# A change to a kernel

A Trainium2 kernel in raw Bass. Each change is traced through the code before it is run; then its result is given, and at the end why.

## The inputs

From the reference program:

~~~python
D_MODEL = 1024
BATCH = 1
SEQ = 256
DEPTH = 2
N_A_LAYERS = DEPTH // 2
N_B_LAYERS = DEPTH - N_A_LAYERS
N_DENSE = (DEPTH + 1) // 2
N_MOE = DEPTH // 2
D_RNN = D_MODEL
N_LRU_BLOCKS = 8
LRU_BW = D_RNN // N_LRU_BLOCKS
CONV_W = 4
LRU_C = 8.0
N_HEADS = 16
HEAD_DIM = 64
D_ATTN = N_HEADS * HEAD_DIM
Q_BLOCK = 128
D_FF = 2816
N_EXPERTS = 8
TOP_K = 2
D_EXP = 3584
EPS = 1e-6
kernel_name = "yoco_rglru_fox_moe_hybrid"
_drawn_inputs = setup_inputs
def setup_inputs(seed: int = 0) -> dict:
    key = jax.random.key(seed)
    ks = jax.random.split(key, 24)
    f32 = jnp.float32
    def nrm(k, shape, fan_in):
        return jax.random.normal(k, shape, f32) * (fan_in ** -0.5)
    x = jax.random.normal(ks[0], (BATCH, SEQ, D_MODEL), f32)
    norm_g = 1.0 + 0.02 * jax.random.normal(ks[1], (DEPTH, 2, D_MODEL), f32)
    lru_w_in = nrm(ks[2], (N_A_LAYERS, D_MODEL, 2 * D_RNN), D_MODEL)
    lru_conv_w = nrm(ks[3], (N_A_LAYERS, CONV_W, D_RNN), CONV_W)
    lru_conv_b = 0.02 * jax.random.normal(ks[4], (N_A_LAYERS, D_RNN), f32)
    lru_gate_w = nrm(ks[5], (N_A_LAYERS, 2, N_LRU_BLOCKS, LRU_BW, LRU_BW), LRU_BW)
    lru_gate_b = 0.1 * jax.random.normal(ks[6], (N_A_LAYERS, 2, D_RNN), f32)
    u = jax.random.uniform(ks[7], (N_A_LAYERS, D_RNN), f32, minval=0.9, maxval=0.999)
    s = u ** (1.0 / LRU_C)
    lru_lambda = jnp.log(s) - jnp.log1p(-s)
    lru_w_out = nrm(ks[8], (N_A_LAYERS, D_RNN, D_MODEL), D_RNN)
    kv_norm_g = 1.0 + 0.02 * jax.random.normal(ks[9], (D_MODEL,), f32)
    w_kvf = nrm(ks[10], (D_MODEL, 2 * D_ATTN + N_HEADS), D_MODEL)
    b_f = 3.0 + 0.5 * jax.random.normal(ks[11], (N_HEADS,), f32)
    fox_w_qg = nrm(ks[12], (N_B_LAYERS, D_MODEL, 2 * D_ATTN), D_MODEL)
    fox_w_o = nrm(ks[13], (N_B_LAYERS, D_ATTN, D_MODEL), D_ATTN)
    mlp_w_gu = nrm(ks[14], (N_DENSE, D_MODEL, 2 * D_FF), D_MODEL)
    mlp_w_down = nrm(ks[15], (N_DENSE, D_FF, D_MODEL), D_FF)
    moe_router = nrm(ks[16], (N_MOE, D_MODEL, N_EXPERTS), D_MODEL)
    moe_w_gu = nrm(ks[17], (N_MOE, N_EXPERTS, D_MODEL, 2 * D_EXP), D_MODEL)
    moe_w_down = nrm(ks[18], (N_MOE, N_EXPERTS, D_EXP, D_MODEL), D_EXP)
    final_norm_g = 1.0 + 0.02 * jax.random.normal(ks[19], (D_MODEL,), f32)
    return {"x": x, "norm_g": norm_g, "lru_w_in": lru_w_in, "lru_conv_w": lru_conv_w,
            "lru_conv_b": lru_conv_b, "lru_gate_w": lru_gate_w, "lru_gate_b": lru_gate_b,
            "lru_lambda": lru_lambda, "lru_w_out": lru_w_out, "kv_norm_g": kv_norm_g,
            "w_kvf": w_kvf, "b_f": b_f, "fox_w_qg": fox_w_qg, "fox_w_o": fox_w_o,
            "mlp_w_gu": mlp_w_gu, "mlp_w_down": mlp_w_down, "moe_router": moe_router,
            "moe_w_gu": moe_w_gu, "moe_w_down": moe_w_down, "final_norm_g": final_norm_g}
def setup_inputs(seed=0):
    import zlib
    import numpy as np
    out = dict(_drawn_inputs(seed))
    spreads = {}
    factors = {'kv_norm_g': 3.728, 'final_norm_g': 2.83}
    for name, (base, spread) in spreads.items():
        noise = np.random.default_rng([zlib.crc32(name.encode()), seed]).standard_normal(out[name].shape)
        drawn = base * np.exp(spread * noise) if base else spread * noise
        out[name] = __import__('jax').numpy.asarray(drawn.astype(out[name].dtype))
    for name, factor in factors.items():
        out[name] = (out[name] * factor).astype(out[name].dtype)
    return out
~~~

## The kernel

This version passes the check below. Parts that the changes do not touch are left out, as marked.

~~~python
from contextlib import ExitStack
import concourse.bass as bass
from concourse import mybir
P = 128
D = 1024
T = 256
NT = T // P
KD = D // P
NHEADS = 16
HD = D // NHEADS
D_FF = 2816
D_EXP = 3584
NE = 8
EPS = 1e-6
# ... lines 15 to 17 left out
UW = 2048
RAW = 6
SPL = 3
LEAD = SPL - 1
HALF = D // 2
PS = 4
NPH = NHEADS // 2
# ... lines 25 to 32 stand in the diff
NPAIR = 4
WIDE = 1024
# ... lines 35 to 45 left out
R_NORM, R_KVN, R_CB, R_CW, R_GB, R_LAM, R_END = 0, 32, 40, 48, 80, 96, 104
def yoco_kernel(nc, x_in, norm_g, lru_w_in, lru_conv_w, lru_conv_b, lru_gate_w, lru_gate_b, lru_lambda,
                lru_w_out, kv_norm_g, w_kvf, b_f, fox_w_qg, fox_w_o, mlp_w_gu, mlp_w_down,
                moe_router, moe_w_gu, moe_w_down, final_norm_g, out):
    f32, f32r, bf16, i32 = mybir.dt.float32, mybir.dt.float32r, mybir.dt.bfloat16, mybir.dt.int32
    ALU, ACT, AX = mybir.AluOpType, mybir.ActivationFunctionType, mybir.AxisListType
    ctx = ExitStack()
    with ctx:
        def sb(name, shape, dt=f32, into=ctx):
            return into.enter_context(nc.sbuf_tensor(name, shape, dt))
        def sem(name):
            return ctx.enter_context(nc.semaphore(name))
        raw = sb("raw", [P, RAW, UW])
        w_hi = sb("w_hi", [P, SPL, UW], f32r)
        w_lo = sb("w_lo", [P, SPL, UW], f32r)
        act_hi = sb("act_hi", [P, KD, T], f32r)
        act_lo = sb("act_lo", [P, KD, T], f32r)
        alt_hi = sb("alt_hi", [P, KD, T], f32r)
        alt_lo = sb("alt_lo", [P, KD, T], f32r)
        x = sb("x", [P, NT, D])
        xs = sb("xs", [P, NT, D])
        ident = sb("ident", [P, P])
        ones = sb("ones", [P, T])
        upto = sb("upto", [P, P])
        before = sb("before", [P, P])
# ... lines 71 to 73 left out
        cols = sb("cols", [P, R_END])
# ... lines 75 to 79 left out
        bf_col = sb("bf_col", [NHEADS, 1])
        head_1 = sb("head_1", [P, NHEADS])
        ss = sb("ss", [P, 4, NT])
        msq = sb("msq", [P, 4, NT])
        rstd = sb("rstd", [P, 4, NT])
        neghalf = sb("neghalf", [P, NT])
# ... lines 86 to 120 left out
            k_T = sb("k_T", [P, KD, T], f32, att)
            q_T = sb("q_T", [P, KD, T], f32, att)
            v_sb = sb("v_sb", [P, NT, D], f32, att)
            f_s = sb("f_s", [NHEADS, 8, T], f32, att)
            c_neg = sb("c_neg", [P, T], f32r, att)
            c_sel = sb("c_sel", [P, NPH, P], f32r, att)
# ... lines 127 to 131 left out
            hid_hi = sb("hid_hi", [P, 2, 512], f32r, ffn)
            hid_lo = sb("hid_lo", [P, 2, 512], f32r, ffn)
            silu = sb("silu", [P, WIDE], f32, ffn)
            hid = sb("hid", [P, WIDE], f32, ffn)
# ... lines 136 to 143 left out
        banks2 = [ctx.enter_context(nc.psum_tensor(f"bank{2 * i}_{2 * i + 1}", [P, WIDE], f32)) for i in range(4)]
# ... lines 145 to 149 left out
        bank = [banks2[i // 2][:, (i % 2) * 512:(i % 2 + 1) * 512] for i in range(8)]
# ... lines 151 to 153 left out
        hi_done, lo_done, unit_used = sem("hi_done"), sem("lo_done"), sem("unit_used")
        x0_loaded, x1_loaded, rows_loaded, bf_loaded, gatew_loaded = (sem(n) for n in ("x0_loaded", "x1_loaded", "rows_loaded", "bf_loaded", "gatew_loaded"))
        first_hi, first_lo, rstd0_ready, msq0_ready = sem("first_hi"), sem("first_lo"), sem("rstd0_ready"), sem("msq0_ready")
        smallw_loaded, gfin_loaded, stored = (sem(n) for n in ("smallw_loaded", "gfin_loaded", "stored"))
        blank, consts = sem("blank"), sem("consts")
        rows_T, cols_ready = sem("rows_T"), sem("cols_ready")
# ... lines 160 to 165 stand in the diff
        sig_done, loga_ready, decay_done, bx_done, sqrt_done, gelu_done = (sem(n) for n in ("sig_done", "loga_ready", "decay_done", "bx_done", "sqrt_done", "gelu_done"))
        yl_ready, alt_hi_done, alt_lo_done, x_added = (sem(n) for n in ("yl_ready", "alt_hi_done", "alt_lo_done", "x_added"))
        silu_done, h_done, hid_hi_done, hid_lo_done = (sem(n) for n in ("silu_done", "h_done", "hid_hi_done", "hid_lo_done"))
        f_done, f_abs, f_exp, c_blank, c_ready, c_hi_done, c_lo_done, c_sel_ready = (sem(n) for n in ("f_done", "f_abs", "f_exp", "c_blank", "c_ready", "c_hi_done", "c_lo_done", "c_sel_ready"))
        k_ready, v_ready, q_ready, tg_ready = (sem(n) for n in ("k_ready", "v_ready", "q_ready", "tg_ready"))
# ... lines 171 to 183 left out
        def square(w, col_half, k_half):
            return w.rearrange("(k p) n -> p k n", p=P)[:, 4 * k_half:4 * k_half + 4, HALF * col_half:HALF * col_half + HALF]
        w_in, w_out, w_gu, w_dn = lru_w_in[0], lru_w_out[0], mlp_w_gu[0], mlp_w_down[0]
        w_qg, w_o = fox_w_qg[0], fox_w_o[0]
        dn_v = w_dn.rearrange("(k p) n -> p k n", p=P)
# ... lines 189 to 201 left out
        def _(sp):
            def load(u, n, width, src):
                if not (isinstance(n, int) and u + RAW * n < RAW):
                    sp.wait_ge(lo_done, units(u, n) - RAW + 1)
                dst = raw[:, u % RAW, :].rearrange("p (k n) -> p k n", n=width)
                sp.dma_start(dst, src).then_inc(raw_full[u % RAW], 16)
# ... lines 208 to 217 left out
            with sp.Fori(0, (PAIRS - 1) // 2) as i:
                for m in range(2):
                    u = U_FF + 2 + 3 * m
# ... lines 221 to 231 stand in the diff
                load(U_O + c, 0, HALF, square(w_o, c % 2, c // 2))
# ... lines 233 to 258 left out
        def _(pool):
# ... lines 260 to 271 left out
            g.affine_select(out=before[:], in_=ones[:, 0:P], compare_op=ALU.is_ge, fill=0.0, base=-1,
# ... lines 273 to 284 stand in the diff
                g.tensor_scalar(msq[:, 0, t:t + 1], ss[:, 0, t:t + 1], 1.0 / D, EPS, ALU.mult, ALU.add).then_inc(msq0_ready, 1)
                pool.wait_ge(msq0_ready, t + 1)
                g.tensor_tensor(rstd[:, 0, t:t + 1], msq[:, 0, t:t + 1], neghalf[:, 0:1], ALU.pow).then_inc(ready, 1)
# ... lines 288 to 298 stand in the diff
            pool.dma_start(gmoe_bc[:], norm_g[1, 1].partition_broadcast(P)).then_inc(gmoe_loaded, 16)
# ... lines 300 to 321 left out
            g.tensor_tensor(zeros[:, 0:2], neghalf[:], neghalf[:], ALU.add).then_inc(y_most_stored, 1)
            pool.wait_ge(y_most_stored, 1)
            for t in range(NT):
# ... lines 325 to 331 stand in the diff
            def split_hi(u, n=0):
                act.wait_ge(raw_full[u % RAW], raw_count(u, n))
                if not (isinstance(n, int) and u + RAW * n < SPL):
                    act.wait_ge(unit_used, units(u, n) - SPL + 1)
# ... lines 336 to 350 stand in the diff
                             (R_CW, lru_conv_w[0].rearrange("w (c p) -> (w c) p", p=P)),
# ... lines 352 to 355 left out
            squares(0)
            act.wait_ge(raw_full[0], raw_count(0, 0))
# ... lines 358 to 364 stand in the diff
            def last_tap(u):
                act.wait_ge(unit_used, u + 1)
# ... lines 367 to 427 left out
            a.activation(wf_hi[:], wf_raw[:], ACT.Copy).then_inc(small_hi, 1)
# ... lines 429 to 488 stand in the diff
                    act.wait_ge(pv_done, i)
                a.activation(prob_T[:], banks2[1][:].rearrange("p (e n) -> p e n", e=2)[:, :, 0:3 * P], ACT.Copy).then_inc(pt_ready, 1)
# ... lines 491 to 611 left out
        def _(dve):
            v = nc.vector
            chain = [0]
            def link(ins):
                chain[0] += 1
                ins.then_inc(link_v, 1)
                dve.wait_ge(link_v, chain[0])
            def split_lo(u, n=0):
                dve.wait_ge(hi_done, units(u, n) + 1)
                v.tensor_tensor(w_lo[:, u % SPL, :], raw[:, u % RAW, :], w_hi[:, u % SPL, :].bitcast(f32),
                                ALU.subtract).then_inc(lo_done, 1)
# ... lines 623 to 639 stand in the diff
                link(v.tensor_tensor(s(3), s(2), s(4), ALU.mult))
                link(v.tensor_tensor(s(4), s(3), s(3), ALU.mult))
            def log1p_series(s, powers):
                for n in powers:
                    if n == 15:
                        link(v.tensor_scalar(s(5), s(4), 1.0 / n, None, ALU.mult))
                    else:
                        link(v.scalar_tensor_tensor(out=s(5), in0=s(5), scalar=1.0 / n, in1=s(4), op0=ALU.add, op1=ALU.mult))
            def log_sigmoid(s, z_min, out_scale, out):
# ... lines 649 to 659 stand in the diff
            link(v.tensor_copy(cols[:], bank[7][:, 0:R_END]))
            lam = cols[:, R_LAM:R_LAM + KD]
# ... lines 662 to 665 left out
            for t, ready in enumerate((rstd0_ready, rstd_ready)):
                dve.wait_ge(ready, 1)
# ... lines 668 to 677 stand in the diff
                part = slice(2 * c, 2 * c + 2)
                dve.wait_ge(gelu_done, c + 1)
                v.tensor_tensor(gelu[:, part, :], gelu[:, part, :], rc[:, part, :], ALU.mult).then_inc(yl_ready, 1)
            def gated_lo(c):
                part = slice(2 * c, 2 * c + 2)
# ... lines 683 to 756 left out
            v.tensor_tensor(wf_lo[:], wf_raw[:], wf_hi[:].bitcast(f32), ALU.subtract).then_inc(small_lo, 1)
            router_gain = cols[:, R_NORM + 3 * KD:R_NORM + 4 * KD].rearrange("p (c o) -> p c o", o=1)
            v.tensor_tensor(rt_g[:], rt_raw[:], router_gain.to_broadcast([P, KD, NE]), ALU.mult).then_inc(small_lo, 1)
# ... lines 760 to 831 stand in the diff
                    dve.wait_ge(pt_done, i - 1)
# ... lines 833 to 838 left out
            def norms(i):
# ... lines 840 to 842 left out
                for e in range(2):
# ... lines 844 to 852 stand in the diff
                                       op0=ALU.mult, op1=ALU.add, accum_out=ms3[:, 1, t:t + 1]).then_inc(sq3_dve, 1)
# ... lines 854 to 1029 left out
            for half in range(2):
                for t in range(NT):
                    w = slice(HALF * half, HALF * half + HALF)
                    dve.wait_ge(scattered, 2 * half + t + 1)
                    last = v.scalar_tensor_tensor(out=x[:, t, w], in0=bank[2 * t + half], scalar=gate_l[:, t:t + 1], in1=x[:, t, w],
                                                  op0=ALU.mult, op1=ALU.add)
                    if half:
# ... lines 1037 to 1043 stand in the diff
                                       op0=ALU.mult, op1=ALU.mult).then_inc(out_ready, 1)
        @block.tensor
        def _(pe):
            t_ = nc.tensor
            def mm3(dst, l_hi, l_lo, r_hi, r_lo, start, stop):
                t_.matmul(dst, l_lo, r_hi, start=start, stop=False)
                t_.matmul(dst, l_hi, r_lo, start=False, stop=False)
                return t_.matmul(dst, l_hi, r_hi, start=False, stop=stop)
            def unit_ready(u, n=0):
                pe.wait_ge(lo_done, units(u, n) + 1)
            def stationary_unit(u, n, a_hi, a_lo, dst, first_count=None, between=None):
                if u == 0:
                    pe.wait_ge(first_lo, 1)
                else:
                    unit_ready(u, n)
                for f in range(2):
                    if f and between:
                        between()
                    for k in range(KD):
                        if first_count is not None and f == 0:
                            pe.wait_ge(act_lo_done, first_count + k + 1)
                            if u == 0 and k == KD // 2:
                                unit_ready(u)
                        w = slice(k * 256 + f * P, k * 256 + f * P + P)
                        last = mm3(dst[:, f * T:(f + 1) * T], w_hi[:, u % SPL, w], w_lo[:, u % SPL, w],
                                   a_hi[:, k, :], a_lo[:, k, :], k == 0, k == KD - 1)
                last.then_inc(unit_used, 1)
            def moving_unit(u, a_hi, a_lo, k_half, dst, before_k=None):
                unit_ready(u)
                for k in range(4):
                    kk = 4 * k_half + k
                    if before_k:
                        before_k(kk)
                    for t in range(NT):
                        w = slice(k * 512, k * 512 + 512)
                        last = mm3(dst[t][:], a_hi[:, kk, t * P:(t + 1) * P], a_lo[:, kk, t * P:(t + 1) * P],
                                   w_hi[:, u % SPL, w], w_lo[:, u % SPL, w], kk == 0, kk == KD - 1)
                last.then_inc(unit_used, 1)
            def moving_unit_by_t(u, a_hi, a_lo, k_half, dst, half_done, before_k=None, between=None):
                unit_ready(u)
                for t in range(NT):
                    if t and between:
                        between()
                    for k in range(4):
                        kk = 4 * k_half + k
                        if before_k and t == 0:
                            before_k(kk)
                        w = slice(k * 512, k * 512 + 512)
# ... lines 1092 to 1114 stand in the diff
                if c == 0:
                    pe.wait_ge(gatew_loaded, 16)
# ... lines 1117 to 1126 left out
            for u in range(8):
                if u >= 4:
                    pe.wait_ge(xc_ready, 2 * (u - 4) + 2)
# ... lines 1130 to 1144 stand in the diff
                pe.wait_ge(hid_lo_done, p + 1)
                for k in range(2):
                    for t in range(NT):
                        h = slice(k * T + t * P, k * T + (t + 1) * P)
                        for half in range(2):
                            w = slice(k * D + half * HALF, k * D + half * HALF + HALF)
# ... lines 1151 to 1159 stand in the diff
                    u = U_FF + 3 * m - 1
                    pe.wait_ge(h_done, 2 * i + m - 1)
                    ff_gate_up(u, i, m)
                    ff_down(u + 2, i, 2 * i + m - 1, m - 1, False, False)
# ... lines 1164 to 1186 stand in the diff
            pe.wait_ge(v_ready, 4)
# ... lines 1188 to 1406 left out
~~~

## The check

Each version is built for the chip and then run in the instruction-level simulator with its race detector on. The run must end, and the outputs must be finite and agree with the reference within bounds. A version can fail by a data race, a semaphore race, a deadlock, NaN or inf, wrong values, a read of memory that it has not written, or a refusal by the build. The simulator fills memory that was never written with NaN and refuses most reads of bytes that still belong to an earlier tile.

## Change 1, to the kernel above

~~~diff
--- before.py
+++ after.py
@@ -25,8 +25,8 @@
 U_XB, U_GB, U_OUT = 0, 4, 8
 PAIRS = D_FF // (2 * P)
 U_FF = 12
-U_K = U_FF + 3 * PAIRS
-U_V, U_Q, U_G, U_O = U_K + 4, U_K + 8, U_K + 12, U_K + 16
+U_V = U_FF + 3 * PAIRS
+U_K, U_Q, U_G, U_O = U_V + 4, U_V + 8, U_V + 12, U_V + 16
 U_MOE = U_O + 4
 JU = 42
 J6 = JU // RAW
@@ -160,6 +160,7 @@
         small_hi, small_lo = sem("small_hi"), sem("small_lo")
         lam_abs, lam_exp = sem("lam_abs"), sem("lam_exp")
         sq_act, sq_dve, msq_ready, rstd_ready, xs_ready = (sem(n) for n in ("sq_act", "sq_dve", "msq_ready", "rstd_ready", "xs_ready"))
+        ms_ready, rms_ready, xs_act_ready, w_part, d_part, hT_done = (sem(n) for n in ("ms_ready", "rms_ready", "xs_act_ready", "w_part", "d_part", "hT_done"))
         norm_T, act_hi_done, act_lo_done = sem("norm_T"), sem("act_hi_done"), sem("act_lo_done")
         link_v = sem("link_v")
         tap_ready, xc_ready, gates_done, half_ready = (sem(n) for n in ("tap_ready", "xc_ready", "gates_done", "half_ready"))
@@ -221,11 +222,11 @@
                     load(u, i, 256, cols256(w_gu, 2 * i + 1 + m))
                     load(u + 1, i, 256, cols256(w_gu, 2 * i + 1 + m + PAIRS))
                     load(u + 2, i, D, dn_v[:, bass.ds(4 * i + 2 * m, 2), :])
-            load(U_K - 1, 0, D, dn_v[:, 2 * PAIRS - 2:2 * PAIRS, :])
+            load(U_V - 1, 0, D, dn_v[:, 2 * PAIRS - 2:2 * PAIRS, :])
+            for c in range(4):
+                load(U_V + c, 0, HALF, square(w_kvf[:, D:2 * D], c // 2, c % 2))
             for c in range(4):
                 load(U_K + c, 0, 256, cols256(w_kvf, c))
-            for c in range(4):
-                load(U_V + c, 0, HALF, square(w_kvf[:, D:2 * D], c // 2, c % 2))
             for c in range(8):
                 load(U_Q + c, 0, 256, cols256(w_qg, c))
             for c in range(4):
@@ -273,12 +274,10 @@
                             pattern=[[1, P]], channel_multiplier=-1).then_inc(consts, 1)
             g.affine_select(out=mask2[:, P:2 * P], in_=mask2[:, P:2 * P], compare_op=ALU.is_ge, fill=NEG, base=0,
                             pattern=[[-1, P]], channel_multiplier=1).then_inc(consts, 1)
-            def norm_scale(n):
-                pool.wait_ge(sq_act, n + 1)
-                pool.wait_ge(sq_dve, n + 1)
-                g.tensor_scalar(msq[:, n, :], ss[:, n, :], 1.0 / D, EPS, ALU.mult, ALU.add).then_inc(msq_ready, 1)
-                pool.wait_ge(msq_ready, n)
-                g.tensor_tensor(rstd[:, n, :], msq[:, n, :], neghalf[:], ALU.pow).then_inc(rstd_ready, 1)
+            def inverse_rms(n):
+                for t in range(NT):
+                    pool.wait_ge(ms_ready, 2 * (n - 1) + t + 1)
+                    g.tensor_tensor(rstd[:, n, t:t + 1], msq[:, n, t:t + 1], neghalf[:, 0:1], ALU.pow).then_inc(rms_ready, 1)
             g.memset(zeros[:], 0.0).then_inc(zeros_ready, 1)
             for t, (squared, ready) in enumerate(((sq_act, rstd0_ready), (sq_dve, rstd_ready))):
                 pool.wait_ge(squared, 1)
@@ -288,11 +287,13 @@
             pool.dma_start(wf_raw[:], w_kvf.rearrange("(k p) n -> p k n", p=P)[:, :, 2 * D:]).then_inc(smallw_loaded, 16)
             pool.dma_start(rt_raw[:], moe_router[0].rearrange("(k p) n -> p k n", p=P)).then_inc(smallw_loaded, 16)
             pool.dma_start(bf_col[:], b_f.rearrange("(h o) -> h o", o=1)).then_inc(bf_loaded, 16)
-            norm_scale(1)
+            inverse_rms(1)
             pool.wait_ge(zeros_ready, 1)
+            pool.wait_ge(unit_used, U_FF + 5)
             for b in range(ROWS // P):
                 pool.dma_start(tok_rows[b * P:(b + 1) * P, :], zeros[:]).then_inc(tok_blank, 16)
-            norm_scale(2)
+            inverse_rms(2)
+            pool.wait_ge(unit_used, U_K + 1)
             for b in range(ROWS // P):
                 pool.dma_start(y_rows[b * P:(b + 1) * P, :], zeros[:]).then_inc(y_blank, 16)
             pool.wait_ge(s_done, NPH)
@@ -325,7 +326,11 @@
                 for c, into in enumerate((xs, xs_g)):
                     g.indirect_dma_start(out=into[:, t, :], out_offset=None, in_=y_rows[:, :],
                                          in_offset=bass.IndirectOffsetOnAxis(ap=row_i[:, c, t:t + 1], axis=0)).then_inc(y_back[t][c], 16)
-            norm_scale(3)
+            pool.wait_ge(sq_act, 2)
+            pool.wait_ge(sq_dve, 2)
+            g.tensor_scalar(msq[:, 3, :], ss[:, 3, :], 1.0 / D, EPS, ALU.mult, ALU.add).then_inc(msq_ready, 1)
+            pool.wait_ge(msq_ready, 1)
+            g.tensor_tensor(rstd[:, 3, :], msq[:, 3, :], neghalf[:], ALU.pow).then_inc(rstd_ready, 1)
         @block.scalar
         def _(act):
             a = nc.scalar
@@ -336,15 +341,22 @@
                 a.activation(w_hi[:, u % SPL, :], raw[:, u % RAW, :], ACT.Copy).then_inc(hi_done, 1)
             def squares(n):
                 a.activation(xs[:, 0, :], x[:, 0, :], ACT.Square, accum_out=ss[:, n, 0:1]).then_inc(sq_act, 1)
-            def norm_hi(m, gain, hi, lo_before=None):
+            def norm_hi(gain, hi):
                 for c in range(KD):
-                    if lo_before is not None:
-                        if c % 2 == 0:
-                            act.wait_ge(act_lo_done, lo_before + c + 2)
-                    elif c % 2 == 0:
-                        act.wait_ge(norm_T, 4 * m + c // 2 + 1)
+                    if c % 2 == 0:
+                        act.wait_ge(norm_T, c // 2 + 1)
                     a.activation(hi[:, c, :], bank[c // 2][:, (c % 2) * T:(c % 2 + 1) * T], ACT.Copy,
                                  scale=cols[:, gain + c:gain + c + 1]).then_inc(act_hi_done, 1)
+            def block_hi(n, t, gain, hi):
+                for c in range(KD):
+                    if c % 2 == 0:
+                        act.wait_ge(norm_T, 4 + 8 * (n - 1) + 4 * t + c // 2 + 1)
+                    lo = (c % 2) * T + t * P
+                    a.activation(hi[:, c, t * P:(t + 1) * P], bank[4 + c // 2][:, lo:lo + P], ACT.Copy,
+                                 scale=cols[:, gain + c:gain + c + 1]).then_inc(act_hi_done, 1)
+            def scale_half(n):
+                act.wait_ge(rms_ready, 2 * n)
+                a.activation(xs[:, 1, HALF:], x[:, 1, HALF:], ACT.Copy, scale=rstd[:, n, 1:2]).then_inc(xs_act_ready, 1)
             for row, src in ((R_NORM, norm_g.rearrange("l s (c p) -> (l s c) p", p=P)),
                              (R_KVN, kv_norm_g.rearrange("(c p) -> c p", p=P)),
                              (R_CB, lru_conv_b[0].rearrange("(c p) -> c p", p=P)),
@@ -358,7 +370,7 @@
             a.activation(w_hi[:, 0, 0:UW // 2], raw[:, 0, 0:UW // 2], ACT.Copy).then_inc(first_hi, 1)
             a.activation(w_hi[:, 0, UW // 2:], raw[:, 0, UW // 2:], ACT.Copy).then_inc(hi_done, 1)
             act.wait_ge(cols_ready, 1)
-            norm_hi(0, R_NORM, act_hi)
+            norm_hi(R_NORM, act_hi)
             split_hi(1)
             act.wait_ge(lam_abs, 1)
             a.activation(lam_s[:, 1, :], lam_s[:, 0, :], ACT.Exp, scale=-1.0).then_inc(lam_exp, 1)
@@ -429,60 +441,67 @@
             split_hi(11)
             split_hi(12)
             split_hi(13)
-            act.wait_ge(x_added, 3)
-            squares(1)
-            norm_hi(1, R_NORM + KD, act_hi)
+            block_hi(1, 0, R_NORM + KD, act_hi)
+            scale_half(1)
+            block_hi(1, 1, R_NORM + KD, act_hi)
             split_hi(U_FF + LEAD)
             def ff_silu(u_gate, n, p, m):
                 act.wait_ge(unit_used, units(u_gate, n) + 1)
-                if not (isinstance(p, int) and p == 0):
-                    act.wait_ge(h_done, p)
+                act.wait_ge(h_done, p)
                 a.activation(silu[:, 0:512], bank[4 + 2 * (m % 2)][:], ACT.Silu).then_inc(silu_done, 1)
             def ff_hid(p, m):
                 act.wait_ge(h_done, p + 1)
                 a.activation(hid_hi[:, m % 2, :], hid[:, 0:512], ACT.Copy).then_inc(hid_hi_done, 1)
-            ff_silu(U_FF, 0, 0, 0)
+            act.wait_ge(unit_used, U_FF + 1)
+            a.activation(silu[:, 0:512].rearrange("p (t n) -> p t n", t=NT),
+                         banks2[0][:].rearrange("p (t n) -> p t n", t=NT)[:, :, 0:256], ACT.Silu).then_inc(silu_done, 1)
             split_hi(U_FF + 1 + LEAD)
-            ff_hid(0, 0)
-            split_hi(U_FF + 2 + LEAD)
+            act.wait_ge(hT_done, 1)
+            a.activation(hid_hi[:, 0, :], bank[4][:], ACT.Copy).then_inc(hid_hi_done, 1)
             with act.Fori(0, (PAIRS - 1) // 2) as i:
                 for m in (1, 2):
                     u = U_FF + 3 * m - 1
                     p = 2 * i + m
+                    split_hi(u + LEAD, i)
                     ff_silu(u, i, p, m)
                     split_hi(u + 1 + LEAD, i)
                     act.wait_ge(unit_used, units(u, i))
                     ff_hid(p, m)
                     split_hi(u + 2 + LEAD, i)
-                    split_hi(u + 3 + LEAD, i)
-            act.wait_ge(x_added, 6)
-            squares(2)
-            norm_hi(2, R_KVN, alt_hi)
-            norm_hi(2, R_NORM + 2 * KD, act_hi, 2 * KD)
-            act.wait_ge(f_abs, 1)
-            a.activation(f_s[:, 2, :], f_s[:, 1, :], ACT.Exp, scale=-1.0).then_inc(f_exp, 1)
-            split_hi(U_K + LEAD)
+            split_hi(U_V + 1)
+            block_hi(2, 0, R_KVN, alt_hi)
+            split_hi(U_V + 2)
+            scale_half(2)
+            block_hi(2, 1, R_KVN, alt_hi)
             for k in range(1, 13):
-                if k == 6:
+                if k == 2:
+                    act.wait_ge(act_lo_done, 5 * KD)
+                    for c in range(KD):
+                        a.activation(act_hi[:, c, :], bank[4 + c // 2][:, (c % 2) * T:(c % 2 + 1) * T], ACT.Copy,
+                                     scale=cols[:, R_NORM + 2 * KD + c:R_NORM + 2 * KD + c + 1]).then_inc(act_hi_done, 1)
+                if k == 5:
+                    act.wait_ge(f_abs, 1)
+                    a.activation(f_s[:, 2, :], f_s[:, 1, :], ACT.Exp, scale=-1.0).then_inc(f_exp, 1)
+                if k == 9:
                     act.wait_ge(c_ready, 1)
                     act.wait_ge(c_blank, 1)
                     for row in (0, 64):
                         a.activation(c_neg[row:row + NHEADS, :], f_s[:, 0, :], ACT.Copy, scale=-1.0).then_inc(c_hi_done, 1)
-                if 1 <= k <= 4:
-                    act.wait_ge(unit_used, U_K + k)
-                    a.activation(k_T[:, 2 * k - 2:2 * k, :], bank[4 + (k - 1) % 2][:].rearrange("p (c n) -> p c n", c=2),
-                                 ACT.Copy).then_inc(k_ready, 1)
-                if k in (6, 8):
-                    half = (k - 6) // 2
-                    act.wait_ge(unit_used, U_K + k)
+                if k in (2, 4):
+                    half = (k - 2) // 2
+                    act.wait_ge(unit_used, U_V + k)
                     for t in range(NT):
                         a.activation(v_sb[:, t, HALF * half:HALF * half + HALF], bank[2 * half + t][:], ACT.Copy).then_inc(v_ready, 1)
+                if 5 <= k <= 8:
+                    act.wait_ge(unit_used, U_V + k)
+                    a.activation(k_T[:, 2 * (k - 5):2 * (k - 5) + 2, :], bank[4 + (k - 5) % 2][:].rearrange("p (c n) -> p c n", c=2),
+                                 ACT.Copy).then_inc(k_ready, 1)
                 if 9 <= k <= 12:
-                    act.wait_ge(unit_used, U_K + k)
+                    act.wait_ge(unit_used, U_V + k)
                     a.activation(q_T[:, 2 * (k - 9):2 * (k - 9) + 2, :], bank[4 + (k - 9) % 2][:].rearrange("p (c n) -> p c n", c=2),
                                  ACT.Copy, scale=HD ** -0.5).then_inc(q_ready, 1)
                 if k < 12:
-                    split_hi(U_K + k + LEAD)
+                    split_hi(U_V + k + LEAD)
             def probs_T(i):
                 act.wait_ge(pt_done, i + 1)
                 if i:
@@ -623,17 +642,45 @@
             def squares(n):
                 v.tensor_tensor_reduce(out=xs[:, 1, :], in0=x[:, 1, :], in1=x[:, 1, :], scale=1.0, scalar=0.0,
                                        op0=ALU.mult, op1=ALU.add, accum_out=ss[:, n, 1:2]).then_inc(sq_dve, 1)
-            def scale_x(n):
-                dve.wait_ge(rstd_ready, n + 1)
-                for t in range(NT):
-                    v.tensor_scalar(xs[:, t, :], x[:, t, :], rstd[:, n, t:t + 1], None, ALU.mult).then_inc(xs_ready, 1)
-            def norm_lo(i, gain, hi, lo, chunks=range(KD)):
+            def norm_lo(before, gain, hi, lo, first_bank=0, chunks=range(KD)):
                 for c in chunks:
                     if c % 2 == 0:
-                        dve.wait_ge(act_hi_done, KD * i + c + 2)
-                    v.scalar_tensor_tensor(out=lo[:, c, :], in0=bank[c // 2][:, (c % 2) * T:(c % 2 + 1) * T],
+                        dve.wait_ge(act_hi_done, before + c + 2)
+                    v.scalar_tensor_tensor(out=lo[:, c, :], in0=bank[first_bank + c // 2][:, (c % 2) * T:(c % 2 + 1) * T],
                                            scalar=cols[:, gain + c:gain + c + 1], in1=hi[:, c, :].bitcast(f32),
                                            op0=ALU.mult, op1=ALU.subtract).then_inc(act_lo_done, 1)
+            def block_lo(n, t, gain, hi, lo, chunks=range(KD)):
+                for c in chunks:
+                    if c % 2 == 0:
+                        dve.wait_ge(act_hi_done, KD + 16 * (n - 1) + 8 * t + c + 2)
+                    at = (c % 2) * T + t * P
+                    v.scalar_tensor_tensor(out=lo[:, c, t * P:(t + 1) * P], in0=bank[4 + c // 2][:, at:at + P],
+                                           scalar=cols[:, gain + c:gain + c + 1], in1=hi[:, c, t * P:(t + 1) * P].bitcast(f32),
+                                           op0=ALU.mult, op1=ALU.subtract).then_inc(act_lo_done, 1)
+            def mean_square(n, t, part, so_far, into, count_sem=None):
+                ins = v.tensor_tensor_reduce(out=xs[:, t, part], in0=x[:, t, part], in1=x[:, t, part], scale=1.0 / D, scalar=so_far,
+                                             op0=ALU.mult, op1=ALU.add, accum_out=into)
+                if count_sem is None:
+                    link(ins)
+                else:
+                    ins.then_inc(count_sem, 1)
+            def block0_norm(n):
+                dve.wait_ge(x_added, 4 * (n - 1) + 2)
+                mean_square(n, 0, slice(0, D), EPS, msq[:, n, 0:1], ms_ready)
+                dve.wait_ge(rms_ready, 2 * n - 1)
+                v.tensor_scalar(xs[:, 0, :], x[:, 0, :], rstd[:, n, 0:1], None, ALU.mult).then_inc(xs_ready, 1)
+            def block1_first_half(n):
+                dve.wait_ge(x_added, 4 * (n - 1) + 3)
+                mean_square(n, 1, slice(0, HALF), EPS, ss[:, n, 1:2])
+            def block1_second_half(n):
+                dve.wait_ge(x_added, 4 * (n - 1) + 4)
+                mean_square(n, 1, slice(HALF, D), ss[:, n, 1:2], msq[:, n, 1:2], ms_ready)
+            def block1_scale(n):
+                dve.wait_ge(rms_ready, 2 * n)
+                v.tensor_scalar(xs[:, 1, 0:HALF], x[:, 1, 0:HALF], rstd[:, n, 1:2], None, ALU.mult).then_inc(xs_ready, 1)
+            def add_half(t, half):
+                w = slice(HALF * half, HALF * half + HALF)
+                v.tensor_tensor(x[:, t, w], x[:, t, w], bank[2 * half + t][:], ALU.add).then_inc(x_added, 1)
             def log1p_ratio(s):
                 link(v.tensor_scalar(s(3), s(2), 2.0, None, ALU.add))
                 link(v.reciprocal(s(4), s(3)))
@@ -649,11 +696,6 @@
                 link(v.scalar_tensor_tensor(out=s(5), in0=s(5), scalar=1.0, in1=s(3), op0=ALU.add, op1=ALU.mult))
                 link(v.scalar_tensor_tensor(out=s(5), in0=s(5), scalar=-2.0, in1=z_min, op0=ALU.mult, op1=ALU.add))
                 link(v.tensor_scalar(out, s(5), out_scale, None, ALU.mult))
-            def add_to_x(count_sem, banks, halves=(0, 1)):
-                for t in range(NT):
-                    for half in halves:
-                        part = x[:, t, HALF * half:HALF * half + HALF]
-                        v.tensor_tensor(part, part, banks(t, half), ALU.add).then_inc(count_sem, 1)
             dve.wait_ge(x1_loaded, 16)
             squares(0)
             dve.wait_ge(rows_T, 1)
@@ -668,10 +710,10 @@
                 v.tensor_scalar(xs[:, t, :], x[:, t, :], rstd[:, 0, t:t + 1], None, ALU.mult).then_inc(xs_ready, 1)
             dve.wait_ge(first_hi, 1)
             v.tensor_tensor(w_lo[:, 0, 0:UW // 2], raw[:, 0, 0:UW // 2], w_hi[:, 0, 0:UW // 2].bitcast(f32), ALU.subtract).then_inc(first_lo, 1)
-            norm_lo(0, R_NORM, act_hi, act_lo, range(KD // 2))
+            norm_lo(0, R_NORM, act_hi, act_lo, 0, range(KD // 2))
             dve.wait_ge(hi_done, 1)
             v.tensor_tensor(w_lo[:, 0, UW // 2:], raw[:, 0, UW // 2:], w_hi[:, 0, UW // 2:].bitcast(f32), ALU.subtract).then_inc(lo_done, 1)
-            norm_lo(0, R_NORM, act_hi, act_lo, range(KD // 2, KD))
+            norm_lo(0, R_NORM, act_hi, act_lo, 0, range(KD // 2, KD))
             split_lo(1)
             split_lo(2)
             def gated(c):
@@ -760,72 +802,94 @@
             v.memset(top2[:], 3e38)
             split_lo(11)
             split_lo(12)
+            dve.wait_ge(w_part, 1)
+            add_half(0, 0)
+            dve.wait_ge(w_part, 2)
+            add_half(0, 1)
+            block0_norm(1)
             dve.wait_ge(unit_used, U_OUT + 3)
-            add_to_x(x_added, lambda t, half: bank[2 * half + t][:], (0,))
-            split_lo(13)
+            add_half(1, 0)
+            block1_first_half(1)
+            block_lo(1, 0, R_NORM + KD, act_hi, act_lo, range(0, 4))
             dve.wait_ge(unit_used, U_OUT + 4)
-            add_to_x(x_added, lambda t, half: bank[2 * half + t][:], (1,))
-            dve.wait_ge(x_added, 4)
-            squares(1)
-            scale_x(1)
-            norm_lo(1, R_NORM + KD, act_hi, act_lo)
+            add_half(1, 1)
+            block1_second_half(1)
+            block_lo(1, 0, R_NORM + KD, act_hi, act_lo, range(4, 8))
+            block1_scale(1)
+            block_lo(1, 1, R_NORM + KD, act_hi, act_lo)
+            split_lo(U_FF + 1)
             split_lo(U_FF + LEAD)
-            split_lo(U_FF + 1 + LEAD)
             def ff_hid(u_up, n, p, m):
                 dve.wait_ge(silu_done, p + 1)
                 dve.wait_ge(unit_used, units(u_up, n) + 1)
-                if not (isinstance(p, int) and p == 0):
-                    dve.wait_ge(hid_lo_done, p)
+                dve.wait_ge(hid_lo_done, p)
                 v.tensor_tensor(hid[:, 0:512], silu[:, 0:512], bank[5 + 2 * (m % 2)][:], ALU.mult).then_inc(h_done, 1)
                 dve.wait_ge(hid_hi_done, p + 1)
                 v.tensor_tensor(hid_lo[:, m % 2, :], hid[:, 0:512], hid_hi[:, m % 2, :].bitcast(f32), ALU.subtract).then_inc(hid_lo_done, 1)
-            ff_hid(U_FF + 1, 0, 0, 0)
-            split_lo(U_FF + 2 + LEAD)
+            dve.wait_ge(silu_done, 1)
+            dve.wait_ge(unit_used, U_FF + 2)
+            v.tensor_tensor(hid[:, 0:512].rearrange("p (t n) -> p t n", t=NT), silu[:, 0:512].rearrange("p (t n) -> p t n", t=NT),
+                            banks2[1][:].rearrange("p (t n) -> p t n", t=NT)[:, :, 0:256], ALU.mult).then_inc(h_done, 1)
+            split_lo(U_FF + 1 + LEAD)
+            dve.wait_ge(hid_hi_done, 1)
+            v.tensor_tensor(hid_lo[:, 0, :], bank[4][:], hid_hi[:, 0, :].bitcast(f32), ALU.subtract).then_inc(hid_lo_done, 1)
             with dve.Fori(0, (PAIRS - 1) // 2) as i:
                 for m in (1, 2):
                     u = U_FF + 3 * m - 1
+                    split_lo(u + LEAD, i)
                     split_lo(u + 1 + LEAD, i)
                     ff_hid(u + 1, i, 2 * i + m, m)
                     split_lo(u + 2 + LEAD, i)
-                    split_lo(u + 3 + LEAD, i)
-            dve.wait_ge(unit_used, U_K)
-            add_to_x(x_added, lambda t, half: bank[2 * half + t][:])
-            dve.wait_ge(x_added, 8)
-            squares(2)
-            scale_x(2)
-            norm_lo(2, R_KVN, alt_hi, alt_lo)
-            norm_lo(3, R_NORM + 2 * KD, act_hi, act_lo)
-            v.memset(c_neg[:].bitcast(i32), 0).then_inc(c_blank, 1)
-            dve.wait_ge(f_done, 1)
-            dve.wait_ge(bf_loaded, 16)
-            link(v.tensor_scalar(f_s[:, 0, :], bank[6][0:NHEADS, 0:T], bf_col[:, 0:1], None, ALU.add))
-            v.scalar_tensor_tensor(out=f_s[:, 1, :], in0=f_s[:, 0, :], scalar=-1.0, in1=f_s[:, 0, :], op0=ALU.mult,
-                                   op1=ALU.max).then_inc(f_abs, 1)
-            link(v.tensor_scalar(f_s[:, 6, :], f_s[:, 0, :], 0.0, None, ALU.min))
-            split_lo(U_K + LEAD)
+            dve.wait_ge(d_part, 1)
+            add_half(0, 0)
+            add_half(0, 1)
+            block0_norm(2)
+            dve.wait_ge(d_part, 2)
+            add_half(1, 0)
+            block1_first_half(2)
+            block_lo(2, 0, R_KVN, alt_hi, alt_lo, range(0, 2))
+            dve.wait_ge(unit_used, U_V)
+            add_half(1, 1)
+            block_lo(2, 0, R_KVN, alt_hi, alt_lo, range(2, 4))
+            split_lo(U_V + 1)
+            block1_second_half(2)
+            block_lo(2, 0, R_KVN, alt_hi, alt_lo, range(4, 8))
+            block1_scale(2)
+            split_lo(U_V + 2)
+            block_lo(2, 1, R_KVN, alt_hi, alt_lo)
             f_step = lambda n: f_s[:, n, :]
             for k in range(1, 12):
-                if k == 1:
+                if k == 2:
+                    norm_lo(5 * KD, R_NORM + 2 * KD, act_hi, act_lo, 4)
+                    v.memset(c_neg[:].bitcast(i32), 0).then_inc(c_blank, 1)
+                if k in (3, 4):
+                    e = k - 3
+                    part = slice(64 * e, 64 * e + 64)
+                    of_pair = head_1[part, :].rearrange("p (i e) -> p i e", e=2)[:, :, e:e + 1]
+                    v.tensor_copy(c_sel[part, :, :], of_pair.to_broadcast([64, NPH, P])).then_inc(c_sel_ready, 1)
+                if k == 5:
+                    dve.wait_ge(f_done, 1)
+                    dve.wait_ge(bf_loaded, 16)
+                    link(v.tensor_scalar(f_s[:, 0, :], bank[6][0:NHEADS, 0:T], bf_col[:, 0:1], None, ALU.add))
+                    v.scalar_tensor_tensor(out=f_s[:, 1, :], in0=f_s[:, 0, :], scalar=-1.0, in1=f_s[:, 0, :], op0=ALU.mult,
+                                           op1=ALU.max).then_inc(f_abs, 1)
+                    link(v.tensor_scalar(f_s[:, 6, :], f_s[:, 0, :], 0.0, None, ALU.min))
+                if k == 6:
                     dve.wait_ge(f_exp, 1)
                     log1p_ratio(f_step)
-                if k == 2:
-                    log1p_series(f_step, (15, 13, 11, 9))
-                if k == 3:
-                    log1p_series(f_step, (7, 5, 3))
-                if k == 4:
+                    log1p_series(f_step, (15, 13))
+                if k == 7:
+                    log1p_series(f_step, (11, 9, 7, 5))
+                if k == 8:
+                    log1p_series(f_step, (3,))
                     log_sigmoid(f_step, f_s[:, 6, :], 1.0, f_s[:, 7, :])
                     v.tensor_tensor_scan(f_s[:, 0, :], ones[0:NHEADS, :], f_s[:, 7, :], 0.0, ALU.mult, ALU.add).then_inc(c_ready, 1)
-                if k == 7:
+                if k == 10:
                     dve.wait_ge(c_hi_done, 2)
                     for row in (32, 96):
                         v.scalar_tensor_tensor(out=c_neg[row:row + NHEADS, :], in0=f_s[:, 0, :], scalar=-1.0,
                                                in1=c_neg[0:NHEADS, :].bitcast(f32), op0=ALU.mult, op1=ALU.subtract).then_inc(c_lo_done, 1)
-                if k in (8, 9):
-                    e = k - 8
-                    part = slice(64 * e, 64 * e + 64)
-                    of_pair = head_1[part, :].rearrange("p (i e) -> p i e", e=2)[:, :, e:e + 1]
-                    v.tensor_copy(c_sel[part, :, :], of_pair.to_broadcast([64, NPH, P])).then_inc(c_sel_ready, 1)
-                split_lo(U_K + k + LEAD)
+                split_lo(U_V + k + LEAD)
             def maxima(i):
                 dve.wait_ge(s_done, i + 1)
                 if i >= 2:
@@ -844,9 +908,6 @@
                     for t, cut in enumerate((slice(0, P), slice(P, 3 * P))):
                         last = v.tensor_scalar(prob[:, b + e, cut], prob[:, b + e, cut], pinv[:, b + e, t:t + 1], None, ALU.mult)
                 last.then_inc(p_norm, 1)
-            def add_half(t, half):
-                w = slice(HALF * half, HALF * half + HALF)
-                v.tensor_tensor(x[:, t, w], x[:, t, w], bank[2 * half + t][:], ALU.add).then_inc(x_added, 1)
             def square_rest(t):
                 dve.wait_ge(x_added, 11 + t)
                 v.tensor_tensor_reduce(out=xs[:, t, HALF:], in0=x[:, t, HALF:], in1=x[:, t, HALF:], scale=1.0 / D, scalar=ms3[:, 0, t:t + 1],
@@ -1037,7 +1098,7 @@
                         last.then_inc(x_final, 1)
             dve.wait_ge(x_final, 2)
             squares(3)
-            dve.wait_ge(rstd_ready, 4)
+            dve.wait_ge(rstd_ready, 2)
             dve.wait_ge(gfin_loaded, 16)
             for t in range(NT):
                 v.scalar_tensor_tensor(out=xs[:, t, :], in0=x[:, t, :], scalar=rstd[:, 3, t:t + 1], in1=gfin_bc[:],
@@ -1092,23 +1153,46 @@
                         last = mm3(dst[t][:], a_hi[:, kk, t * P:(t + 1) * P], a_lo[:, kk, t * P:(t + 1) * P],
                                    w_hi[:, u % SPL, w], w_lo[:, u % SPL, w], kk == 0, kk == KD - 1)
                     last.then_inc(unit_used if t else half_done, 1)
+            def moving_part(u, t, a_hi, a_lo, k_half, dst, before_k=None, pause=None):
+                unit_ready(u)
+                for k in range(4):
+                    kk = 4 * k_half + k
+                    if before_k:
+                        before_k(kk)
+                    if pause and k == 3:
+                        pause()
+                    w = slice(k * 512, k * 512 + 512)
+                    last = mm3(dst[:], a_hi[:, kk, t * P:(t + 1) * P], a_lo[:, kk, t * P:(t + 1) * P],
+                               w_hi[:, u % SPL, w], w_lo[:, u % SPL, w], kk == 0, kk == KD - 1)
+                return last
             def keep_warm(n, b=7):
                 for _ in range(n):
                     t_.matmul(bank[b][:, 0:T], ones[:, 0:P], ones[:], start=True, stop=True)
-            def transpose_x(n):
+            def transpose_x():
                 for t in range(NT):
-                    pe.wait_ge(xs_ready, 2 * n + t + 1)
+                    pe.wait_ge(xs_ready, t + 1)
                     for c in range(KD):
                         dst = bank[c // 2][:, (c % 2) * T + t * P:(c % 2) * T + (t + 1) * P]
                         last = t_.transpose(dst, xs[:, t, c * P:(c + 1) * P], ident[:])
                         if t == NT - 1 and c % 2:
                             last.then_inc(norm_T, 1)
+            def transpose_block(n, t):
+                pe.wait_ge(xs_ready, 2 * n + t + 1)
+                if t:
+                    pe.wait_ge(act_lo_done, KD + 16 * (n - 1) + KD)
+                for c in range(KD):
+                    if t and c == KD // 2:
+                        pe.wait_ge(xs_act_ready, n)
+                    at = (c % 2) * T + t * P
+                    last = t_.transpose(bank[4 + c // 2][:, at:at + P], xs[:, t, c * P:(c + 1) * P], ident[:])
+                    if c % 2:
+                        last.then_inc(norm_T, 1)
             pe.wait_ge(consts, 5)
             keep_warm(4, 6)
             pe.wait_ge(rows_loaded, 6 * 16)
             t_.transpose(bank[7][:, 0:R_END], rows[0:R_END, :], ident[0:R_END, 0:R_END]).then_inc(rows_T, 1)
             keep_warm(2, 6)
-            transpose_x(0)
+            transpose_x()
             pe.wait_ge(cols_ready, 1)
             def lru_gates(c):
                 pe.wait_ge(xc_ready, c + 1)
@@ -1130,15 +1214,24 @@
                 stationary_unit(u, 0, act_hi, act_lo, bank[4 + u % 4], 0 if u == 0 else None,
                                 (lambda: two_gates(u - 2)) if 2 <= u <= 5 else None)
             pe.wait_ge(sig_done, 2 * KD)
-            for c in range(4):
-                moving_unit(U_OUT + c, alt_hi, alt_lo, c // 2, [bank[2 * (c % 2)], bank[2 * (c % 2) + 1]],
-                            (lambda kk: pe.wait_ge(alt_lo_done, kk // 2 + 1)) if c % 2 == 0 else None)
+            gated_ready = lambda kk: pe.wait_ge(alt_lo_done, kk // 2 + 1)
+            moving_unit(U_OUT, alt_hi, alt_lo, 0, bank[0:2], gated_ready)
+            moving_unit(U_OUT + 1, alt_hi, alt_lo, 0, bank[2:4])
+            moving_part(U_OUT + 2, 0, alt_hi, alt_lo, 1, bank[0], gated_ready).then_inc(w_part, 1)
+            moving_part(U_OUT + 3, 0, alt_hi, alt_lo, 1, bank[2]).then_inc(w_part, 1)
+            moving_part(U_OUT + 2, 1, alt_hi, alt_lo, 1, bank[1]).then_inc(unit_used, 1)
             pe.wait_ge(gelu_done, 4)
-            keep_warm(7)
-            pe.wait_ge(x_added, 4)
-            transpose_x(1)
-            def ff_gate_up(u, n, m, first_count=None):
-                stationary_unit(u, n, act_hi, act_lo, bank[4 + 2 * (m % 2)], first_count)
+            moving_part(U_OUT + 3, 1, alt_hi, alt_lo, 1, bank[3], None, lambda: transpose_block(1, 0)).then_inc(unit_used, 1)
+            def first_pair_part(u, t, dst):
+                unit_ready(u)
+                for k in range(KD):
+                    pe.wait_ge(act_lo_done, KD + KD * t + k + 1)
+                    w = slice(k * 256, k * 256 + 256)
+                    last = mm3(dst[:, 0:256], act_hi[:, k, t * P:(t + 1) * P], act_lo[:, k, t * P:(t + 1) * P],
+                               w_hi[:, u % SPL, w], w_lo[:, u % SPL, w], k == 0, k == KD - 1)
+                return last
+            def ff_gate_up(u, n, m):
+                stationary_unit(u, n, act_hi, act_lo, bank[4 + 2 * (m % 2)])
                 stationary_unit(u + 1, n, act_hi, act_lo, bank[5 + 2 * (m % 2)])
             def ff_down(u, n, p, m, first, last_one):
                 unit_ready(u, n)
@@ -1151,9 +1244,18 @@
                             last = mm3(bank[2 * half + t][:], hid_hi[:, m % 2, h], hid_lo[:, m % 2, h],
                                        w_hi[:, u % SPL, w], w_lo[:, u % SPL, w], first and k == 0, last_one and k == 1)
                 last.then_inc(unit_used, 1)
-            ff_gate_up(U_FF, 0, 0, KD)
-            ff_gate_up(U_FF + 2, 0, 1)
-            pe.wait_ge(act_lo_done, 2 * KD)
+            first_pair_part(U_FF, 0, bank[0])
+            transpose_block(1, 1)
+            first_pair_part(U_FF, 1, bank[1]).then_inc(unit_used, 1)
+            first_pair_part(U_FF + 1, 0, bank[2])
+            first_pair_part(U_FF + 1, 1, bank[3]).then_inc(unit_used, 1)
+            stationary_unit(U_FF + 2, 0, act_hi, act_lo, bank[6])
+            pe.wait_ge(h_done, 1)
+            for t in range(NT):
+                for k in range(2):
+                    last = t_.transpose(bank[4][:, k * T + t * P:k * T + (t + 1) * P], hid[:, t * 256 + k * P:t * 256 + (k + 1) * P], ident[:])
+            last.then_inc(hT_done, 1)
+            stationary_unit(U_FF + 3, 0, act_hi, act_lo, bank[7])
             ff_down(U_FF + 4, 0, 0, 0, True, False)
             with pe.Fori(0, (PAIRS - 3) // 2) as i:
                 for m in (2, 3):
@@ -1164,23 +1266,43 @@
             u = U_FF + 3 * (PAIRS - 1) - 1
             pe.wait_ge(h_done, PAIRS - 2)
             ff_gate_up(u, 0, PAIRS - 1)
-            ff_down(u + 2, 0, PAIRS - 2, PAIRS - 2, False, False)
-            ff_down(u + 3, 0, PAIRS - 1, PAIRS - 1, False, True)
-            keep_warm(9)
-            pe.wait_ge(x_added, 8)
-            transpose_x(2)
+            def ff_down_part(u, p, t, final, pause=None):
+                unit_ready(u)
+                pe.wait_ge(hid_lo_done, p + 1)
+                for half in range(2):
+                    for k in range(2):
+                        if pause and half and k:
+                            pause()
+                        h = slice(k * T + t * P, k * T + (t + 1) * P)
+                        w = slice(k * D + half * HALF, k * D + half * HALF + HALF)
+                        last = mm3(bank[2 * half + t][:], hid_hi[:, p % 2, h], hid_lo[:, p % 2, h],
+                                   w_hi[:, u % SPL, w], w_lo[:, u % SPL, w], False, final and k == 1)
+                        if pause and k and not half:
+                            last.then_inc(d_part, 1)
+                return last
+            ff_down_part(U_V - 2, PAIRS - 2, 0, False)
+            ff_down_part(U_V - 1, PAIRS - 1, 0, True).then_inc(d_part, 1)
+            ff_down_part(U_V - 2, PAIRS - 2, 1, False).then_inc(unit_used, 1)
+            pe.wait_ge(h_done, PAIRS)
+            ff_down_part(U_V - 1, PAIRS - 1, 1, True, lambda: transpose_block(2, 0)).then_inc(unit_used, 1)
+            def kv_ready(t):
+                return lambda kk: pe.wait_ge(act_lo_done, 3 * KD + KD * t + kk + 1)
+            moving_part(U_V, 0, alt_hi, alt_lo, 0, bank[0], kv_ready(0))
+            moving_part(U_V + 1, 0, alt_hi, alt_lo, 1, bank[0], kv_ready(0))
+            transpose_block(2, 1)
+            moving_part(U_V, 1, alt_hi, alt_lo, 0, bank[1], kv_ready(1)).then_inc(unit_used, 1)
+            moving_part(U_V + 1, 1, alt_hi, alt_lo, 1, bank[1], kv_ready(1)).then_inc(unit_used, 1)
+            for c in (2, 3):
+                moving_unit(U_V + c, alt_hi, alt_lo, c % 2, bank[2:4])
             pe.wait_ge(small_lo, 2)
+            pe.wait_ge(act_lo_done, 6 * KD)
             for k in range(KD):
-                pe.wait_ge(act_lo_done, 2 * KD + k + 1)
                 last = mm3(bank[6][0:NHEADS, 0:T], wf_hi[:, k, :], wf_lo[:, k, :], alt_hi[:, k, :], alt_lo[:, k, :], k == 0, k == KD - 1)
             last.then_inc(f_done, 1)
             for c in range(4):
                 if c >= 2:
                     pe.wait_ge(k_ready, c - 1)
                 stationary_unit(U_K + c, 0, alt_hi, alt_lo, bank[4 + c % 2])
-            pe.wait_ge(act_lo_done, 4 * KD)
-            for c in range(4):
-                moving_unit(U_V + c, alt_hi, alt_lo, c % 2, [bank[2 * (c // 2)], bank[2 * (c // 2) + 1]])
             for c in range(4):
                 pe.wait_ge(k_ready if c < 2 else q_ready, 3 + c if c < 2 else c - 1)
                 stationary_unit(U_Q + c, 0, act_hi, act_lo, bank[4 + c % 2])
~~~

### Trace

1. Hunks, in order.
   - Unit order: V precedes K. U_V=45, U_K=49, U_Q=53, U_O=61, so U_MOE stays 65.
   - Six new semaphores are created.
   - SP loads the V squares before the K columns.
   - Pool: `inverse_rms` replaces `norm_scale(1)` and `norm_scale(2)`. Two `unit_used` waits are added, and norm 3 is inlined.
   - ACT: `block_hi` and `scale_half` are new, the first FF pair changes, splits shift by one unit, and the k loop is reordered.
   - DVE: per-block norms, split residual adds, first pair by token block, reordered k loop, `rstd_ready` 2 at the end.
   - PE: `moving_part`, `transpose_block`, `first_pair_part`, `ff_down_part`; `keep_warm` is dropped in two places.

2. Output projection. Units 8 and 9 start banks 0-1 and 2-3 with k_half 0. Then come 10/t0 (bank 0, `w_part` 1), 11/t0 (bank 2, `w_part` 2), 10/t1 (bank 1, `unit_used` 11) and 11/t1 (bank 3, `unit_used` 12). Each bank gets kk 0..3 then 4..7, with start only at kk 0. DVE adds bank 0 after `w_part` 1, bank 2 after 2, bank 1 after `unit_used` 11 and bank 3 after 12. PE is in another bank each time. `split_hi(13)` replaces unit 10's slot and waits for 11, so both parts of unit 10 are finished.

3. Can the pause inside 11/t1 deadlock? It waits `xs_ready` 3. DVE reaches that after `w_part` 2, `x_added` 2, `ms_ready` 1 and Pool's `rms_ready` 1, none of which needs unit 11/t1. Norm 0 left `xs_ready` at 2. The transposes use banks 4-7, after `gelu_done` 4. The LRU readers of those banks are largely in left-out lines; the printed wait covers the gelu readers. Closed as far as printed.

4. Counts for norm 1. `norm_T` is 4 after `transpose_x`. Block 0 raises it 5..8 and block 1 9..12, and `block_hi` waits 4+0+0+1=5 and 4+4+1=9. `act_hi_done` starts at 8, and `block_lo` waits 10..16 then 18..24. `act_lo_done` reaches 16, then 24. `transpose_block(1, 1)` waits `act_lo_done` 8+8=16, so DVE has left all of banks 4-7 before PE writes there. ACT and DVE never share a bank: DVE waits for both chunks of a bank while ACT moves on. The PSUM skill page's bank-by-quadrant collision rule is respected.

5. Mean square. `scale=1.0 / D, scalar=EPS` goes straight into msq for block 0. Block 1 goes through `ss[:, n, 1:2]`, which `link` waits on before the second half reads it as a pointer scalar. This matters because the Vector page says program order does not make such a read safe. `square_rest` uses the same seed form. `ms_ready` goes 1,2 then 3,4, and Pool waits 2(n-1)+t+1. The xs overwrites follow `rms_ready`, so the squares' scratch writes are complete. ACT's half waits `rms_ready` 2n, which follows DVE's last scratch write to that half. PE waits `xs_act_ready` before c=4. Ordered.

6. First pair. `first_pair_part` gives tokens by 256 features: gate in banks 0,1 and up in 2,3. PE's `act_lo_done` waits (9..16, 17..24) follow every residual add. ACT reads `banks2[0]` after `unit_used` 13, and DVE reads `banks2[1]` after 14. hid holds t*256+n; the transpose of column t*256+k*P goes to bank 4 at k*T+t*P, the layout `ff_down` slices. Bank 4's last norm read had ended by `act_lo_done` 24. The lo subtraction reads bank 4, and PE's next write there (m=2) follows `hid_lo_done` 1 in `ff_down`.

7. Split ring. Before the loop units 14 and 15 are split. Trip i=0, m=1 has u=14: splits 16, 17, 18, with waits `unit_used` 14, 15, 16.
   - PE needs unit 15 (split after silu 0, wait 13), then 16, then 17.
   - Unit 18 comes after `ff_hid(1)`, whose `h_done` 2 needs only `unit_used` 16.
   - At i=2, m=2, u=29: splits 31, 32, 33; ACT's hid wait at `unit_used` 29 frees the hid slot, because unit 28 was the down unit of p=4.
   - The last trip, u=41, splits 43, 44, 45. Unit 45 waits for 43 only, which the gate/up units give. Then come 46, 47 and 48..58. No gap or duplicate.

8. Final down. 43/t0, 44/t0 (`d_part` 1), 43/t1 (`unit_used` 44), then 44/t1, with `d_part` 2 after half 0, k 1 and `unit_used` 45 at the end. Hid slots 1 and 0 belong to p=9 and p=10 and both stay live. The pause waits `xs_ready` 5: norm 1 left 4, and DVE's `block0_norm(2)` needs only `d_part` 1. Banks 4-7 are free by `h_done` 11. Before `block0_norm(2)`, `split_lo(45)` needs `split_hi(45)`, which waits 43. No cycle.

9. Norm 2. `norm_T` 13..20, `act_hi_done` 26..40 and `act_lo_done` 25..40 match `kv_ready(0)` = 25..32 and `kv_ready(1)` = 33..40. `x_added` 6, 7 and 8 match. DVE's `split_lo(46)` needs `split_hi(46)` (`unit_used` 44), issued before `block_hi(2, 0)`. `split_hi(47)` waits 45, and DVE's second half does not depend on it. PE's unit 46/t0 needs `lo_done` 47, given before `block_lo` 4..8. Closed.

10. V, f, K. V half 0 lies in banks 0,1 and is done at `unit_used` 47 = U_V+2. Half 1 lies in 2,3 at 49. `square(..., c // 2, c % 2)` matches these halves. At k=2 ACT waits `act_lo_done` 40, rereads banks 4-7 with the third gain, and DVE waits 42..48. PE waits 6*KD=48 before writing bank 6 or 4. Could V starve? Unit 48 needs `split_lo(48)` at k=1, which waits for nothing later than `unit_used` 46. Closed.

11. ACT at k=5 waits `f_abs`. DVE reaches k=5 after `split_lo(51)`, given by ACT k=4. `f_done` needs units up to 48 and `act_lo_done` 48. K copies at k=5..8 wait `unit_used` 50..53 and alternate banks 4,5. PE's `k_ready` 1, 2, 3, 4 waits match. The series 15,13 / 11,9,7,5 / 3 is complete before k=8's scan. ACT's k=9 wait on `c_ready` needs `hi_done` only through k=7's unit 54. c_neg's blank, hi and lo order holds: k=2, 9, 10.

12. Removed semaphore counts. `sq_act` and `sq_dve` now hold 1 after norm 0 and reach 2 at norm 3. `msq_ready` is 1 and `rstd_ready` 2, matching the new waits. `x_added` is still 8 and `xs_ready` still 6 entering attention. `norm_T` is 20 instead of 12, and the act counts are 48 instead of 32. Any later waits on those are in left-out lines.

13. Pool's new waits, `unit_used` 17 and 50, cannot block a producer. `inverse_rms(1)` precedes the first. The second follows `inverse_rms(2)`, and the printed order leaves no norm 1 or 2 work behind it. Early c_sel writes at k=3,4 follow `unit_used` 45, so the dense FF buffers are no longer read even if they share bytes.

14. No fault follows from the printed lines. The riskiest access is the reuse of banks 4-7 by block 1's transposes and then by f and K. It is closed by `act_lo_done` 16, 32 and 48. What remains is the unseen users of the changed counters. The forecast is a pass.

Verdict before the run: it passes the check (chance of passing: 83 in 100).

### Result

The version passed the check. It also gave the right result on a Trainium2 chip.

## Why change 1 passed

A near version failed with a data race:

~~~text
PsumBankConflict: PSUM bank conflict (core 0): Activation READ(bank6_7) and the earlier DVE READ(bank6_7) both use PSUM bank 6, partitions 0-31, and nothing orders them: the earlier instruction is DVE instruction #219 and engine Activation is only synchronized with DVE instructions through #217.
[cut]
~~~

From that version to this one:

~~~diff
--- before.py
+++ after.py
@@ -476,4 +476,5 @@
             for k in range(1, 13):
                 if k == 2:
+                    act.wait_ge(act_lo_done, 5 * KD)
                     for c in range(KD):
                         a.activation(act_hi[:, c, :], bank[4 + c // 2][:, (c % 2) * T:(c % 2 + 1) * T], ACT.Copy,
~~~

The tightest place is ACT's second read of banks 4-7 at k=2, while DVE may still run `block_lo(2, 1, R_KVN, alt_hi, alt_lo)` on them. `act.wait_ge(act_lo_done, 5 * KD)` waits for 40, which is 8 from norm 0, 16 from norm 1 and 16 from norm 2, so every DVE read has ended.

Without it, ACT's newest link to DVE is indirect. `split_hi(U_V + k + LEAD)` at k=1 is unit 48 and waits for `unit_used` 46. PE gives 46 after `moving_part(U_V, 1, ...)`, whose `kv_ready(1)` waits for 33..36. That covers DVE's chunks c=0..3, banks 4 and 5. Chunks 4 and 5 lie in bank 6, counts 37 and 38, and nothing orders them.

The near version's message fits: both reads use bank 6, and ACT is synchronized through #217. Likely #217 is chunk 3 and #219 chunk 5.

The rule comes from the message and from the PSUM skill page: two engines in one bank and quadrant collide even when both only read. The page adds that colliding reads on trn2 raise an error and mostly return wrong data. The near version on a chip is not run. This version was right on the chip.

The trace in hindsight. Step 10 met the deciding line, "At k=2 ACT waits `act_lo_done` 40", and its count is right. It did not say that this wait separates two readers of bank 6. Step 14 named the PE reuse of banks 4-7 instead and listed "`act_lo_done` 16, 32 and 48", without 40.

Step 6 is false in "(9..16, 17..24) follow every residual add": counts 9..12 come before `add_half(1, 1)`. This is harmless, because that add reads bank 3, which PE rewrites only after its waits for 24.

Steps 3, 12 and 13 leaned on left-out lines: LRU readers, later counter users and buffer overlap. The pass settles these doubts for the simulator, and the chip gave the right result.

To carry over. When a change lets one engine reread PSUM banks that another engine is still reading, count how far each indirect semaphore chain orders the other engine's reads, bank by bank, and require a wait that covers the last one.
